# A change to a kernel

A Trainium2 kernel in raw Bass. Each change is traced through the code before it is run; then its result is given, and at the end why.

## The inputs

From the reference program:

~~~python
D_MODEL = 1024
BATCH = 1
SEQ = 2048
DEPTH = 1
DEC_BATCH = 1
DEC_SEQ = 32
PAST_LEN = 4096
CHUNK = 64
Q_BLOCK = 128
FOX_HEADS = 8
FOX_HEAD_DIM = 64
FOX_WIDTH = FOX_HEADS * FOX_HEAD_DIM
GLA_HEADS = 4
GLA_DK = 64
GLA_DV = 128
GLA_KW = GLA_HEADS * GLA_DK
GLA_VW = GLA_HEADS * GLA_DV
GLA_GATE_RANK = 16
GLA_GATE_TEMP = 16.0
MIX_WIDTH = FOX_WIDTH + GLA_VW
D_FF = -(-8 * D_MODEL // (3 * 256)) * 256
EPS = 1e-6
SPLIT_SIZES = (FOX_WIDTH, FOX_WIDTH, FOX_WIDTH, FOX_HEADS,
               GLA_KW, GLA_KW, GLA_VW, GLA_GATE_RANK, GLA_VW)
SPLIT_IDX = tuple(int(s) for s in np.cumsum(SPLIT_SIZES)[:-1])
IN_WIDTH = int(sum(SPLIT_SIZES))
kernel_name = 'fox_gla_parallel_heads_stream_step'
_drawn_inputs = setup_inputs
def setup_inputs(seed: int = 0) -> dict:
    key = jax.random.key(seed)
    ks = jax.random.split(key, 20)
    nrm = lambda k, shape, s=1.0: s * jax.random.normal(k, shape, jnp.float32)
    return {
        'x_prompt': nrm(ks[0], (BATCH, SEQ, D_MODEL)),
        'x_sample': nrm(ks[1], (DEC_BATCH, DEC_SEQ, D_MODEL)),
        'cache_fox_k': nrm(ks[2], (DEPTH, DEC_BATCH, PAST_LEN, FOX_HEADS, FOX_HEAD_DIM)),
        'cache_fox_v': nrm(ks[3], (DEPTH, DEC_BATCH, PAST_LEN, FOX_HEADS, FOX_HEAD_DIM)),
        'cache_fox_logf': jax.nn.log_sigmoid(1.0 + nrm(ks[4], (DEPTH, DEC_BATCH, PAST_LEN, FOX_HEADS))),
        'state_gla': nrm(ks[5], (DEPTH, DEC_BATCH, GLA_HEADS, GLA_DK, GLA_DV), 0.5),
        'norm1_g': 1.0 + nrm(ks[6], (DEPTH, D_MODEL), 0.02),
        'w_in': nrm(ks[7], (DEPTH, D_MODEL, IN_WIDTH), D_MODEL ** -0.5),
        'w_gate2': nrm(ks[8], (DEPTH, GLA_GATE_RANK, GLA_KW), GLA_GATE_RANK ** -0.5),
        'b_gate2': nrm(ks[9], (DEPTH, GLA_KW), 0.1),
        'b_forget': 1.0 + nrm(ks[10], (DEPTH, FOX_HEADS), 0.5),
        'gla_norm_g': 1.0 + nrm(ks[11], (DEPTH, GLA_VW), 0.02),
        'w_out': nrm(ks[12], (DEPTH, MIX_WIDTH, D_MODEL), MIX_WIDTH ** -0.5),
        'norm2_g': 1.0 + nrm(ks[13], (DEPTH, D_MODEL), 0.02),
        'w_gate': nrm(ks[14], (DEPTH, D_MODEL, D_FF), D_MODEL ** -0.5),
        'w_up': nrm(ks[15], (DEPTH, D_MODEL, D_FF), D_MODEL ** -0.5),
        'w_down': nrm(ks[16], (DEPTH, D_FF, D_MODEL), D_FF ** -0.5),
        'final_norm_g': 1.0 + nrm(ks[17], (D_MODEL,), 0.02),
    }
def setup_inputs(seed=0):
    import zlib
    import numpy as np
    out = dict(_drawn_inputs(seed))
    spreads = {}
    factors = {'gla_norm_g': 6.518, 'norm2_g': 4.122, 'final_norm_g': 2.875}
    for name, (base, spread) in spreads.items():
        noise = np.random.default_rng([zlib.crc32(name.encode()), seed]).standard_normal(out[name].shape)
        drawn = base * np.exp(spread * noise) if base else spread * noise
        out[name] = __import__('jax').numpy.asarray(drawn.astype(out[name].dtype))
    for name, factor in factors.items():
        out[name] = (out[name] * factor).astype(out[name].dtype)
    return out
~~~

## The kernel

This version passes the check below. Parts that the changes do not touch are left out, as marked.

~~~python
from contextlib import ExitStack
import numpy as np
import concourse.bass as bass
from concourse import mybir
F32 = mybir.dt.float32
F32R = mybir.dt.float32r
BF16 = mybir.dt.bfloat16
U32 = mybir.dt.uint32
ALU = mybir.AluOpType
ACT = mybir.ActivationFunctionType
AX = mybir.AxisListType
P = 128
D = 1024
KD = D // P
SEQ = 2048
NEW = 32
NTOK = SEQ + NEW
# ... lines 18 to 24 left out
GH = 4
GK = 64
GV = 128
GKW = GH * GK
GVW = GH * GV
# ... lines 30 to 40 left out
SCALE = HD ** -0.5
# ... lines 42 to 49 left out
    def sb(name, shape, dt=F32):
        return ctx.enter_context(nc.sbuf_tensor(name, shape, dt))
    def sem(name):
        sems.append(nc.alloc_semaphore(name))
        return sems[-1]
# ... lines 55 to 81 left out
R_Q, R_GQ, R_GK, R_K, R_F, R_GG = 0, 512, 768, 1024, 1536, 1544
# ... lines 83 to 85 left out
def project(nc, d):
    with ExitStack() as ctx:
        sb, sem, psum = scope(nc, ctx)
# ... lines 89 to 190 left out
        def come(n, b, last):
# ... lines 192 to 302 left out
CH = 128
PJ = PAST // P
def gates(nc, d):
    with ExitStack() as ctx:
        sb, sem, psum = scope(nc, ctx)
        ident = sb("ident_g", [P, P])
        later = sb("later", [P, P])
        ones = sb("ones", [P, 1])
# ... lines 311 to 318 left out
        run = sb("run", [P, 3, NTOK])
# ... lines 320 to 323 left out
        after = sb("after", [P, HEADS])
# ... lines 325 to 408 left out
        def _(dve):
# ... lines 410 to 436 left out
            dve.tensor_tensor_scan(run[0:HEADS, 2, 0:SEQ], ones[0:HEADS].to_broadcast([HEADS, SEQ]), neg[0:HEADS, 2, 0:SEQ],
                                   0.0, ALU.mult, ALU.add).then_inc(c_after, 1)
            dve.tensor_tensor_scan(run[0:HEADS, 2, SEQ:NTOK], ones[0:HEADS].to_broadcast([HEADS, NEW]), neg[0:HEADS, 2, SEQ:NTOK],
                                   0.0, ALU.mult, ALU.add).then_inc(c_after, 1)
            dve.wait_ge(c_after, 3)
            dve.tensor_scalar(fb[:], run[0:HEADS, 2], -1.0 / SCALE, None, ALU.mult).then_inc(biased, 1)
# ... lines 443 to 447 left out
            for g in range(2):
                dve.tensor_tensor_scan(run[:, g], unreset[:], neg[:, g], 0.0, ALU.mult, ALU.add).then_inc(sums, 1)
QT = SEQ // P
NG = 4
GORDER = (3, 2, 1, 0)
# ... lines 453 to 457 left out
def chunk0(u, k):
    before = NG * sum(GORDER[v % 4] + 1 for v in range(u))
# ... lines 460 to 491 left out
def fox_prompt(nc, d):
    with ExitStack() as ctx:
        sb, sem, psum = scope(nc, ctx)
# ... lines 495 to 531 left out
        def _(sp):
            def load_qk(h):
                sp.wait_ge(split_lo, 2 * h + LO_CREDIT)
                sp.dma_start(raw[0:HD, 0], d["zT"][bass.ds(h * HD + R_Q, HD), 0:SEQ]).then_inc(raw_come, 16)
                sp.dma_start(raw[0:HD, 1], d["zT"][bass.ds(h * HD + R_K, HD), 0:SEQ]).then_inc(raw_come, 16)
                sp.dma_start(raw[HD:HD + 1, 1], d["kbias"][bass.ds(h, 1), 0:SEQ]).then_inc(raw_come, 16)
            def load_v(col, b):
                sp.dma_start(va[:, b, :, 0:HD], d["new_v_p"].rearrange("(j p) c -> p j c", p=P)[:, :, bass.ds(col, HD)])\
                    .then_inc(v_come[b], 16)
            def store_pair(pair):
                sp.wait_ge(normed, UNITS * (pair + 1) + NORM_CREDIT)
                sp.sem_inc(pairs, 1)
                sp.dma_start(d["mixf"][0:SEQ, :].rearrange("(j p) c -> p j c", p=P)[:, :, bass.ds(pair * P, P)], osb[:])\
                    .then_inc(stored, 16)
            sp.sem_inc(stored, 16)
# ... lines 547 to 623 left out
        def _(act):
            act.sem_inc(expd, EXP_CREDIT)
            act.sem_inc(pt_full[0], PT_CREDIT)
            def exp(it, u, k, c):
                w = width(u, k, c)
                act.activation(pexp[:, u % 2, k, 512 * c:512 * c + w], ps[:, (chunk0(u, k) + c) % RING, 0:w], ACT.Exp,
                               bias=ntop[:, u % 2, k:k + 1], scale=SCALE).then_inc(expd, 1)
# ... lines 631 to 657 left out
        def _(dve):
            dve.sem_inc(pt_full[1], PT_CREDIT)
            dve.sem_inc(normed, NORM_CREDIT)
            dve.sem_inc(split_lo, LO_CREDIT)
            dve.memset(raw[HD:HD + 1, 0], 1.0).then_inc(ones_set, 1)
            dve.memset(va[:, :, :, HD:HD + 1], 1.0).then_inc(ones_set, 1)
            def score(it, u, k):
# ... lines 665 to 672 left out
                dve.tensor_scalar(ntop[:, u % 2, k:k + 1], top[:], -SCALE, None, ALU.mult).then_inc(ntopped, 1)
# ... lines 674 to 683 left out
            def final(it, u):
# ... lines 685 to 688 left out
                dve.reciprocal(rinv[:], rows[:, :, HD]).then_inc(inverted, 1)
# ... lines 690 to 692 left out
                dve.tensor_tensor(osb[:, NG * G:NG * (G + 1), b * HD:(b + 1) * HD], rows[:, :, 0:HD],
                                  rinv[:].unsqueeze(2).to_broadcast([P, NG, HD]), ALU.mult).then_inc(normed, 1)
# ... lines 695 to 704 left out
KEYS = PAST + NEW
def fox_sample(nc, d):
    with ExitStack() as ctx:
        sb, sem, psum = scope(nc, ctx)
        ident = sb("ident_s", [P, P])
        spread = sb("spread", [NEW, P], BF16)
        mask16 = sb("mask_s", [NEW, NEW], BF16)
        kc = sb("kc", [P, PJ, FOX])
        vc = sb("vc", [P, PJ, FOX])
        kn = sb("kn", [P, HEADS // 2, NEW])
        vn = sb("vn", [NEW, FOX])
# ... lines 716 to 726 left out
        filled, zeroed, q_in, n_in, bias_in = sem("filled_s"), sem("zeroed_s"), sem("q_in"), sem("n_in"), sem("bias_in")
# ... lines 728 to 737 left out
        def _(sp):
            ck = d["cache_fox_k"][0, 0].rearrange("(p j) h c -> p j (h c)", j=PJ)
            cv = d["cache_fox_v"][0, 0].rearrange("(p j) h c -> p j (h c)", j=PJ)
            sp.wait_ge(zeroed, 1)
            for h in range(HEADS):
                g, e = h // 2, h % 2
                col = (h % HG) * NEW
                sp.dma_start(qb[e * HD:(e + 1) * HD, g, col:col + NEW], d["zT"][R_Q + h * HD:R_Q + (h + 1) * HD, SEQ:NTOK]).then_inc(q_in, 16)
# ... lines 746 to 749 left out
            for h in range(HEADS):
# ... lines 751 to 753 left out
                sp.dma_start(d["mixf"][SEQ:NTOK, h * HD:(h + 1) * HD], osb[hh * NEW:(hh + 1) * NEW, g, :]).then_inc(stored, 16)
            sp.wait_ge(stored, 16 * HEADS)
        @block.gpsimd
        def _(pool):
# ... lines 758 to 761 left out
            pool.affine_select(out=spread[:].rearrange("p (h q) -> p h q", q=NEW), in_=spread[:].rearrange("p (h q) -> p h q", q=NEW),
                               compare_op=ALU.not_equal, fill=1.0, base=0, pattern=[[0, HG], [-1, NEW]], channel_multiplier=1).then_inc(filled, 1)
            pool.affine_select(out=mask16[:], in_=mask16[:], compare_op=ALU.is_ge, fill=MASKED, base=0,
                               pattern=[[-1, NEW]], channel_multiplier=1).then_inc(filled, 1)
        @block.tensor
        def _(pe):
# ... lines 768 to 778 left out
            def score(g, c):
# ... lines 780 to 788 left out
                else:
                    pe.wait_ge(n_in, 32)
                    for pr in range(2):
                        pe.matmul(ps[:, bank, 0:NEW], qb[:, 2 * g + pr, :], kn[:, 2 * g + pr, :], start=pr == 0, stop=False)
                    last = pe.matmul(ps[:, bank, 0:NEW], spread[:], mask16[:], start=False, stop=True)
                last.then_inc(scored, 1)
            def turn_exps(g, c):
# ... lines 796 to 799 left out
                for q in range(w):
                    keys = P if c < NCK else NEW
# ... lines 802 to 804 left out
            def times_v(g, c):
# ... lines 806 to 813 left out
                else:
                    pe.matmul(out, pt[0:NEW, n % 2, 0:P], vn[:, vcols], start=False, stop=True).then_inc(o_done, 1)
# ... lines 816 to 829 left out
        def copy_exps(e, copy, g, c):
            n = NPT * g + c
            e.wait_ge(p_turned, n + 1)
            w, keys = (512, P) if c < NCK else (P, NEW)
            copy(pt[0:keys, n % 2, 0:w], ps[0:keys, TP + n % 2, 0:w]).then_inc(pt_full[n % 2], 1)
        @block.scalar
        def _(act):
            for h in range(HEADS):
                g, hh = divmod(h, HG)
                rows = slice(hh * NEW, (hh + 1) * NEW)
                act.dma_start(s[rows, g, 0:PAST], d["pbias"][h, :].partition_broadcast(NEW)).then_inc(bias_in, 16)
                act.dma_start(s[rows, g, PAST:KEYS], d["kbias"][h, SEQ:NTOK].partition_broadcast(NEW)).then_inc(bias_in, 16)
            act.dma_start(kn[:], d["zT"][R_K:R_K + FOX, SEQ:NTOK].rearrange("(g p) t -> p g t", p=P)).then_inc(n_in, 16)
            act.dma_start(vn[:], d["new_v_s"]).then_inc(n_in, 16)
            def exp(g):
                act.wait_ge(ntopped, g + 1)
                act.wait_ge(summed, NPT * (g + 1))
                act.activation(s[:, g], s[:, g], ACT.Exp, bias=ntop[:, g:g + 1], scale=SCALE, accum_out=sums[:, g:g + 1]).then_inc(expd, 1)
# ... lines 848 to 860 left out
        def _(dve):
            dve.memset(qb[:], 0.0).then_inc(zeroed, 1)
# ... lines 863 to 867 left out
            for g in range(NGR):
                copy_keys(NCK * g)
                for c in range(NPT):
# ... lines 871 to 877 left out
                    w = 512 if c < NCK else NEW
                    dve.tensor_tensor(s[:, g, cols], ps[:, SC + n % 2, 0:w], s[:, g, cols], ALU.add).then_inc(summed, 1)
# ... lines 880 to 884 left out
                dve.tensor_scalar(ntop[:, g:g + 1], top[:, g:g + 1], -SCALE, None, ALU.mult).then_inc(ntopped, 1)
            def norm(g):
                dve.wait_ge(expd, g + 1)
                dve.reciprocal(rinv[:, g:g + 1], sums[:, g:g + 1]).then_inc(inverted, 1)
                dve.wait_ge(inverted, g + 1)
                dve.wait_ge(o_done, g + 1)
                for hh in range(HG):
                    rows = slice(hh * NEW, (hh + 1) * NEW)
                    dve.tensor_scalar(osb[rows, g, :], ps[rows, OB_S + g, hh * HD:(hh + 1) * HD], rinv[rows, g:g + 1], None, ALU.mult).then_inc(o_out, 1)
# ... lines 894 to 902 left out
NCH = SEQ // CH
def gla(nc, d):
    with ExitStack() as ctx:
        sb, sem, psum = scope(nc, ctx)
        ident = sb("ident_l", [P, P])
        masks = sb("masks", [P, NL, CH // 2])
        qe = sb("qe", [P, 2, NL + 2, 2, 2, CH])
        kr = sb("kr", [P, 2, 2, CH])
        bs = sb("bs", [P, 2, 2, CH])
        vs = sb("vs", [P, 2, GVW])
        gr = sb("gr", [P, 2, GVW])
        gn = sb("gn", [P, GVW])
        ex = sb("ex", [P, 2, NL + 2, 2, CH])
        ke = sb("ke", [P, 2, NL, 2, CH])
# ... lines 917 to 923 stand in the diff
        og = sb("og", [P, 2, GVW])
# ... lines 925 to 937 stand in the diff
        block = ctx.enter_context(nc.Block())
        CREDIT = 2
        def levels(L):
            return [(l, h) for l, h in enumerate(HALVES) if 2 * h <= L]
        def halved(ap, half):
            names = {3: "p g (n a h) -> p g n a h"}
            return ap.rearrange(names[len(ap.shape)], a=2, h=half)
        @block.sync
        def _(sp):
            for b in range(2):
# ... lines 948 to 981 stand in the diff
                sp.wait_ge(stored[b], 32 * (NCH // 2 + 1 + b))
            sp.wait_ge(st_stored, 32)
        def run(e, front, back, between):
            front(-1, 1, NEW)
            back(-1, 1, NEW)
            between()
# ... lines 988 to 995 stand in the diff
            pool.memset(masks[:], 1.0).then_inc(filled, 1)
            pool.wait_ge(filled, 3)
            n = 3
            for l, half in enumerate(HALVES):
                m = masks[:, l, :].rearrange("p (n h) -> p n h", h=half)
                nb = CH // (2 * half)
                pool.affine_select(out=m, in_=m, compare_op=ALU.is_ge, fill=0.0, base=0,
                                   pattern=[[-2 * half, nb], [0, half]], channel_multiplier=1).then_inc(filled, 1)
                n += 1
                pool.wait_ge(filled, n)
                pool.affine_select(out=m, in_=m, compare_op=ALU.is_ge, fill=0.0, base=half - 1,
                                   pattern=[[2 * half, nb], [0, half]], channel_multiplier=-1).then_inc(filled, 1)
# ... lines 1008 to 1043 stand in the diff
                act.activation(ex[:, b, E_K, :, 0:L], ex[:, b, E_K, :, 0:L], ACT.Exp, scale=1.0 / TEMP).then_inc(decays, 1)
            def back(t, b, L):
                act.wait_ge(p_done, t + 2)
                act.activation(kdt[0:L], ps[0:L, 6, 0:2 * P], ACT.Copy).then_inc(kd_out, 1)
                act.wait_ge(o_done, t + 2)
                act.activation(ov[0:L, b], ps[0:L, 5, :], ACT.Copy, scale=GK ** -0.5).then_inc(o_out, 1)
                act.wait_ge(o_out, t + 2)
                act.wait_ge(stored[b], stored_before(t, b))
                if not isinstance(t, int) or t >= 0:
                    act.wait_ge(o_sq, GH * (t + 1))
                for h in range(GH):
                    act.activation(sq[0:L, h], ov[0:L, b, h * GV:(h + 1) * GV], ACT.Square, accum_out=osq[0:L, b, h:h + 1]).then_inc(o_sq, 1)
            run(act, front, back, lambda: None)
        @block.tensor
        def _(pe):
            pe.wait_ge(filled, 3 + 2 * NL)
            pe.wait_ge(zeroed, 4)
            def back(t, b, L):
                pe.wait_ge(k_ready, 2 * (t + 2))
                pe.wait_ge(q_ready0, t + 2)
                pe.wait_ge(q_ready1, t + 2)
                if not isinstance(t, int) or t >= 0:
                    pe.wait_ge(picked, (t + 1))
                    pe.wait_ge(kd_out, t + 1)
                for l, half in levels(L):
                    for g in range(2):
                        c = (l % 2) * 256 + g * 128
                        pe.matmul(ps[0:L, l // 2, c:c + 128].rearrange("p (e t) -> p e t", e=2)[:, :, 0:L // 2],
                                  ke[:, b, l, g, 0:L],
                                  halved(qe[:, b, l, g, :, 0:L], half)[:, :, :, 1, :], start=True, stop=True)
                for g in range(2):
                    pe.matmul(ps[0:L, 4, g * 256:(g + 1) * 256].rearrange("p (e t) -> p e t", e=2)[:, :, 0:L],
                              kr[:, b, g, 0:L], qe[:, b, Q_RAW, g, :, 0:L], start=True, stop=True)
                for g in range(2):
# ... lines 1078 to 1083 stand in the diff
                    pe.wait_ge(st_new, 4 * (t + 1))
                if not isinstance(t, int) or t >= 0:
                    pe.wait_ge(o_out, t + 1)
                for h in range(GH):
                    g, e = divmod(h, 2)
                    o = ps[0:L, 5, h * GV:(h + 1) * GV]
                    pe.matmul(o, att[0:L, h, 0:L], vs[0:L, b, h * GV:(h + 1) * GV], start=True, stop=False)
                    last = pe.matmul(o, qe[:, b, E_B, g, e, 0:L], st[:, g, :], start=False, stop=True)
                last.then_inc(o_done, 1)
                pe.wait_ge(kd_out, t + 2)
                for g in range(2):
                    last = pe.matmul(ps[:, 7, g * 256:(g + 1) * 256], kdt[0:L, g * P:(g + 1) * P],
                                     vs[0:L, b, g * 256:(g + 1) * 256], start=True, stop=True)
                last.then_inc(kv_done, 1)
            run(pe, lambda t, b, L: None, back, lambda: None)
        @block.vector
        def _(dve):
            dve.sem_inc(gated, CREDIT)
            for b in range(2):
# ... lines 1103 to 1114 stand in the diff
                    dve.tensor_tensor(xh[:, :, :, 1, :], bh[:, :, :, 1, :],
# ... lines 1116 to 1125 stand in the diff
                                  ex[:, b, l0:NL, :, 0:L], ALU.mult).then_inc(k_ready, 1)
                dve.tensor_tensor(kd[:, b, :, 0:L], kr[:, b, :, 0:L], ex[:, b, E_K, :, 0:L], ALU.mult).then_inc(k_ready, 1)
                n = NL + 1 - l0
# ... lines 1129 to 1135 stand in the diff
                    nb = L // (2 * half)
                    c = (l % 2) * 256
                    if i:
                        dve.wait_ge(level_picked, n + i)
                    dve.memset(tick[:], 0.0)
                    dve.copy_predicated(
                        halved(att[0:L, :, 0:L], half)[:, :, :, 1, :],
                        masks[0:L, l:l + 1, 0:L // 2].rearrange("p o (n h) -> p o n h", h=half).to_broadcast([L, GH, nb, half]).bitcast(U32),
                        ps[0:L, l // 2, c:c + 256].rearrange("p (a t) -> p a t", a=GH)[:, :, 0:L // 2].rearrange("p a (n h) -> p a n h", h=half))\
                        .then_inc(level_picked, 1)
                dve.wait_ge(level_picked, n + len(levels(L)))
# ... lines 1147 to 1152 stand in the diff
                    rows = slice(e * GK, (e + 1) * GK)
                    dve.scalar_tensor_tensor(out=st[rows, g, :], in0=st[rows, g, :], scalar=ex[rows, b, E_B, g, L - 1:L],
                                             in1=ps[rows, 7, g * 256 + e * GV:g * 256 + (e + 1) * GV],
                                             op0=ALU.mult, op1=ALU.add).then_inc(st_new, 1)
                dve.wait_ge(o_out, t + 2)
                dve.wait_ge(g_ready, t + 2)
                dve.wait_ge(o_sq, GH * (t + 2))
                dve.wait_ge(stored[b], stored_before(t, b))
                dve.tensor_tensor(og[0:L, b], ov[0:L, b], sg[0:L, b], ALU.mult).then_inc(gated, 1)
# ... lines 1162 to 1168 stand in the diff
        ident = sb("ident_m", [P, P])
        eps = sb("eps_m", [P, 1])
        grow = sb("grow_m", [TT, D])
        wraw = sb("wraw_m", [P, 2, D])
        wsp = sb("wsp_m", [P, 2, KD, D], F32R)
# ... lines 1174 to 1186 left out
        come, x_come = [sem("mix_come0"), sem("mix_come1")], [sem("xm_come0"), sem("xm_come1")]
# ... lines 1188 to 1194 left out
        CREDIT = 2
        def steps(e, pre, first, middle, last):
# ... lines 1197 to 1202 left out
            with e.Fori(0, NT // 2 - 2) as i:
# ... lines 1204 to 1222 left out
        def _(sp):
            for b in range(2):
                sp.sem_inc(stored[b], 32)
            def load_mix(t, b):
                sp.wait_ge(m_turned, t - 1 + CREDIT)
                rows = bass.ds(t * TT, TT)
                sp.dma_start(mix[:, b, 0:FOX], d["mixf"][rows, :]).then_inc(come[b], 16)
                sp.dma_start(mix[:, b, FOX:D], d["mixg"][rows, :]).then_inc(come[b], 16)
                sp.dma_start(gq[:, b], d["gsq"][rows, :]).then_inc(come[b], 16)
            def load_x(t, b, tail=False):
                sp.wait_ge(added, t - 1 + CREDIT)
                if tail:
                    sp.dma_start(xin[0:LAST_PROMPT, b], d["x_prompt"][0, (NT - 1) * TT:SEQ, :]).then_inc(x_come[b], 16)
                    sp.dma_start(xin[LAST_PROMPT:TT, b], d["x_sample"][0]).then_inc(x_come[b], 16)
                else:
                    sp.dma_start(xin[:, b], d["x_prompt"][0, bass.ds(t * TT, TT), :]).then_inc(x_come[b], 16)
            def store(t, b):
                sp.wait_ge(added, t + 1 + CREDIT)
                sp.dma_start(d["x2"][bass.ds(t * TT, TT), :], x2[:, b]).then_inc(stored[b], 16)
                sp.wait_ge(h_low, t + 1 + CREDIT)
                sp.wait_ge(h_high, t + 1 + CREDIT)
                sp.dma_start(d["h2T"][bass.ds(t, 1)].rearrange("o p k t -> (o p) k t"), hT[:, b]).then_inc(stored[b], 16)
# ... lines 1245 to 1256 left out
            with sp.Fori(0, NT // 2 - 2) as i:
                load_mix(2 * i + 3, 1)
                load_x(2 * i + 3, 1)
                store(2 * i, 0)
                load_mix(2 * i + 4, 0)
                load_x(2 * i + 4, 0)
                store(2 * i + 1, 1)
            load_mix(NT - 1, 1)
            load_x(NT - 1, 1, tail=True)
            store(NT - 4, 0)
            store(NT - 3, 1)
            store(NT - 2, 0)
            store(NT - 1, 1)
# ... lines 1270 to 1279 left out
        def _(act):
            act.sem_inc(h_high, CREDIT)
# ... lines 1282 to 1285 left out
            def pre(t, b):
                act.wait_ge(come[b], 24 * (t - b) + 48)
                act.activation(gq[:, b], gq[:, b], ACT.Sqrt, scale=1.0 / GV, bias=eps[0:TT]).then_inc(q_root, 1)
            def first(t, b):
                act.wait_ge(m_turned, t + 1 + CREDIT)
                act.wait_ge(multiplied, t - 1 + CREDIT)
                act.activation(mT[:, b, HI].rearrange("p (a k) t -> p a (k t)", a=2), ps[:, 0:2, 0:4 * TT], ACT.Copy).then_inc(m_hi, 1)
            def middle(t, b):
                act.wait_ge(added, t + 1 + CREDIT)
                act.activation(xn[:, b], x2[:, b], ACT.Square, accum_out=msq[:, b:b + 1]).then_inc(squared, 1)
                act.wait_ge(squared, t + 1)
                act.activation(rms[:, b:b + 1], msq[:, b:b + 1], ACT.Sqrt, scale=1.0 / D, bias=eps[0:TT]).then_inc(rooted, 1)
# ... lines 1298 to 1303 left out
        def _(dve):
            dve.sem_inc(added, CREDIT)
            dve.sem_inc(h_low, CREDIT)
            dve.sem_inc(m_lo, CREDIT)
# ... lines 1308 to 1311 left out
            def pre(t, b):
                dve.wait_ge(q_root, t + 1)
                dve.reciprocal(gq[:, b], gq[:, b]).then_inc(q_inv, 1)
                dve.wait_ge(q_inv, t + 1)
                rows = mix[:, b, FOX:D].rearrange("p (h v) -> p h v", h=GH)
                dve.tensor_tensor(rows, rows, gq[:, b].unsqueeze(2).to_broadcast([TT, GH, GV]), ALU.mult).then_inc(m_ready, 1)
# ... lines 1318 to 1321 left out
            def middle(t, b):
                dve.wait_ge(multiplied, t + 1 + CREDIT)
                dve.wait_ge(stored[b], 16 * (t - b) + 32)
                dve.wait_ge(x_come[b], 8 * (t - b) + (32 if isinstance(t, int) and t == NT - 1 else 16))
                dve.tensor_tensor(x2[:, b].rearrange("p (a c) -> p a c", a=2), ps[0:TT, 2 + 2 * b:4 + 2 * b, :],
                                  xin[:, b].rearrange("p (a c) -> p a c", a=2), ALU.add).then_inc(added, 1)
                dve.wait_ge(rooted, t + 1)
                dve.reciprocal(inv[:, b:b + 1], rms[:, b:b + 1]).then_inc(inverted, 1)
                dve.wait_ge(inverted, t + 1)
                dve.scalar_tensor_tensor(out=xn[:, b], in0=x2[:, b], scalar=inv[:, b:b + 1], in1=grow[:],
                                         op0=ALU.mult, op1=ALU.mult).then_inc(scaled, 1)
# ... lines 1333 to 1338 left out
        def _(pe):
            pe.sem_inc(multiplied, CREDIT)
            pe.sem_inc(m_turned, CREDIT)
            pe.wait_ge(filled, 3)
            def turn(rows, bank0):
                for k in range(KD):
                    last = pe.transpose(ps[:, bank0 + k // 4, (k % 4) * TT:(k % 4 + 1) * TT], rows[:, k * P:(k + 1) * P], ident[0:TT, 0:TT])
                return last
            def first(t, b):
                pe.wait_ge(m_ready, t + 1)
                pe.wait_ge(m_lo, t + CREDIT)
                turn(mix[:, b], 0).then_inc(m_turned, 1)
            def middle(t, b):
                if isinstance(t, int) and t == 0:
                    pe.wait_ge(w_lo, KD)
                pe.wait_ge(m_lo, t + 1 + CREDIT)
                pe.wait_ge(added, t - 1 + CREDIT)
# ... lines 1356 to 1363 left out
            def last(t, b):
                pe.wait_ge(scaled, t + 1)
                pe.wait_ge(h_low, t + CREDIT)
                pe.wait_ge(h_high, t + CREDIT)
                turn(xn[:, b], 6).then_inc(h_turned, 1)
# ... lines 1369 to 1377 left out
def ffn(nc, d):
    with ExitStack() as ctx:
        sb, sem, psum = scope(nc, ctx)
# ... lines 1381 to 1399 left out
        filled, g_in, zeroed = sem("filled_n"), sem("g_in_n"), sem("zeroed_n")
# ... lines 1401 to 1415 left out
        def steps(e, prelude, step, between, final):
            prelude()
            step(0, 0, 0, True, False)
            with e.Fori(0, (NF - 2) // 2) as i:
                step(2 * i + 1, 1, 0, True, True)
                step(2 * i + 2, 0, 0, True, True)
            step(NF - 1, 1, 0, True, True, between)
            step(NF, 0, NF, True, True)
            final(0)
            with e.Fori(0, (NF - 2) // 2) as i:
                step(2 * i + NF + 1, 1, NF, True, True)
                step(2 * i + NF + 2, 0, NF, True, True)
            step(STEPS - 1, 1, NF, True, True)
            step(STEPS, 0, NF, False, True)
            final(1)
        def is_last(u):
            return isinstance(u, int) and u >= STEPS - 1
        @block.sync
        def _(sp):
            for b in range(2):
                sp.sem_inc(y_stored[b], 16)
            wg = d["w_gate"][0].rearrange("(k p) f -> p k f", p=P)
            wu = d["w_up"][0].rearrange("(k p) f -> p k f", p=P)
            def load_gu(u, f):
                for s, w in enumerate((wg, wu)):
                    if not isinstance(u, int) or u:
                        sp.wait_ge(gu_lo, 2 * u - 1 + s)
                    sp.dma_start(wraw[:, s], w[:, :, bass.ds(f * P, P)]).then_inc(gu_come[s], 16)
# ... lines 1444 to 1452 left out
            def step(u, par, off, gu, down, between=None):
                if not is_last(u):
                    load_gu(u + 1, 0 if isinstance(u, int) and u == NF - 1 else u + 1 - off)
                if gu:
                    if not isinstance(u, int) or u:
                        sp.wait_ge(d_lo, u)
                    sp.dma_start(draw[:], d["w_down"][0, bass.ds((u - off) * P, P), :]).then_inc(d_come, 16)
                if between:
                    load_h(1)
# ... lines 1462 to 1465 left out
            def final(half):
# ... lines 1467 to 1469 left out
                for t in range(t0, t0 + HT):
# ... lines 1471 to 1473 left out
                    else:
                        sp.dma_start(d["y_p"][t * TT:SEQ, :], yo[0:LAST_PROMPT, t % 2]).then_inc(y_stored[t % 2], 16)
# ... lines 1476 to 1478 left out
            steps(sp, prelude, step, True, final)
# ... lines 1480 to 1482 left out
        def _(pool):
# ... lines 1484 to 1500 left out
            def step(u, par, off, gu, down, between=None):
                if not is_last(u):
                    for s in range(2):
                        lo_gu(u + 1, 1 - par, s)
                        if between and s:
                            lo_h(1, 0)
                if gu:
                    pool.wait_ge(d_hi, u + 1)
                    pool.tensor_tensor(dsp[:, par, LO], draw[:], dsp[:, par, HI].bitcast(F32), ALU.subtract).then_inc(d_lo, 1)
                if between:
                    for b in range(1, NFB):
                        lo_h(1, b)
            steps(pool, prelude, step, True, lambda half: None)
        @block.scalar
        def _(act):
# ... lines 1516 to 1530 left out
            def step(u, par, off, gu, down, between=None):
                for b in range(NFB):
                    if gu:
                        act.wait_ge(gate_done, NFB * u + b + 1)
                        act.activation(silu[:, (par + b) % 2, 0:FB[b] * TT], ps[:, 2 * ((par + b) % 2), 0:FB[b] * TT], ACT.Exp,
                                       scale=-1.0).then_inc(exp_done, 1)
                    if b < 2 and not is_last(u):
                        hi_gu(u + 1, 1 - par, b)
                    if b == 2 and gu:
                        act.wait_ge(d_come, 16 * (u + 1))
                        act.activation(dsp[:, par, HI], draw[:], ACT.Copy).then_inc(d_hi, 1)
                    if gu:
                        act.wait_ge(a_made, NFB * u + b + 1 + A_CREDIT)
                        act.activation(aT[:, par, HI, cols(b)], a32[:, (par + b) % 2, 0:FB[b] * TT], ACT.Copy).then_inc(a_hi, 1)
                    if between and b:
                        hi_h(1, b - 1)
                if between:
                    hi_h(1, NFB - 1)
            def final(half):
                for t in range(half * HT, (half + 1) * HT):
# ... lines 1551 to 1555 left out
                    act.activation(rms[:, b:b + 1], msq[:, b:b + 1], ACT.Sqrt, scale=1.0 / D, bias=eps[0:TT]).then_inc(rooted, 1)
            steps(act, prelude, step, True, final)
        @block.vector
        def _(dve):
            dve.sem_inc(a_made, A_CREDIT)
            dve.sem_inc(added, ADD_CREDIT)
            dve.memset(yacc[:], 0.0).then_inc(zeroed, 1)
            dve.wait_ge(zeroed, 1)
            dve.wait_ge(g_in, 16)
            def adds(v, slot):
                b = slot // 2
                for i in range(4):
# ... lines 1568 to 1570 left out
                    dve.tensor_tensor(y, ps[:, 4 + i, 0:FB[b] * TT], y, ALU.add).then_inc(added, 1)
            def step(u, par, off, gu, down, between=None):
                for b in range(NFB):
                    w = FB[b] * TT
                    q = (par + b) % 2
                    x = silu[:, q, 0:w]
                    n = NFB * u + b + 1
                    if down:
                        adds(u - 1, 2 * b)
                    if gu:
                        dve.wait_ge(exp_done, n)
                        dve.tensor_scalar(x, x, 1.0, None, ALU.add).then_inc(one_done, 1)
                        dve.wait_ge(one_done, n)
                        dve.reciprocal(x, x).then_inc(inv_done, 1)
                        dve.wait_ge(inv_done, n)
                        dve.tensor_tensor(x, ps[:, 2 * q, 0:w], x, ALU.mult).then_inc(silu_done, 1)
                    if down:
                        adds(u - 1, 2 * b + 1)
                    if gu:
                        dve.wait_ge(silu_done, n)
                        dve.wait_ge(up_done, n)
                        dve.tensor_tensor(a32[:, q, 0:w], ps[:, 2 * q + 1, 0:w], x, ALU.mult).then_inc(a_made, 1)
                        dve.wait_ge(a_hi, n)
                        dve.tensor_tensor(aT[:, par, LO, cols(b)], a32[:, q, 0:w], aT[:, par, HI, cols(b)].bitcast(F32),
                                          ALU.subtract).then_inc(a_lo, 1)
            def final(half):
                for t in range(half * HT, (half + 1) * HT):
# ... lines 1598 to 1601 left out
                    dve.tensor_tensor(rows, ps[0:TT, 2 * b:2 * b + 2, :], rows, ALU.add).then_inc(y_added, 1)
                    if not half:
                        y = yacc[:, :, (t % HT) * TT:(t % HT + 1) * TT]
                        dve.memset(y, 0.0).then_inc(zeroed, 1)
                    dve.wait_ge(rooted, t + 1)
                    dve.reciprocal(inv[:, b:b + 1], rms[:, b:b + 1]).then_inc(inverted, 1)
                    dve.wait_ge(inverted, t + 1)
                    dve.scalar_tensor_tensor(out=yo[:, b], in0=x2[:, b], scalar=inv[:, b:b + 1], in1=grow[:],
                                             op0=ALU.mult, op1=ALU.mult).then_inc(y_done, 1)
                if not half:
                    dve.wait_ge(zeroed, 1 + HT)
            steps(dve, lambda: None, step, True, final)
        @block.tensor
        def _(pe):
# ... lines 1616 to 1644 left out
            def step(u, par, off, gu, down, between=None):
                start = u // NF if isinstance(u, int) and u in (0, NF) else None
                for slot in range(2 * NFB):
                    if gu:
                        gate_up(u, par, slot // 2, slot % 2, start)
                    if down:
                        downs(u - 1, 1 - par, slot)
# ... lines 1652 to 1707 left out
~~~

## The check

Each version is built for the chip and then run in the instruction-level simulator with its race detector on. The run must end, and the outputs must be finite and agree with the reference within bounds. A version can fail by a data race, a semaphore race, a deadlock, NaN or inf, wrong values, a read of memory that it has not written, or a refusal by the build. The simulator fills memory that was never written with NaN and refuses most reads of bytes that still belong to an earlier tile.

## Change 1, to the kernel above

~~~diff
--- before.py
+++ after.py
@@ -917,7 +917,7 @@
         kd = sb("kd", [P, 2, 2, CH])
         kdt = sb("kdt", [P, 2 * P])
         att = sb("att", [P, GH, CH])
-        eg = sb("eg", [P, GVW])
+        eg = sb("eg", [P, 2, GVW])
         sg = sb("sg", [P, 2, GVW])
         ov = sb("ov", [P, 2, GVW])
         sq = sb("sq", [P, GH, GV])
@@ -925,13 +925,17 @@
         osq = sb("osq", [P, 2, GH])
         st = sb("st", [P, 2, GV])
         tick = sb("tick", [P, 1])
+        ones = sb("ones_l", [P, 1])
         ps = psum("ps_gla")
         filled, g_in, zeroed = sem("filled_l"), sem("gn_in"), sem("zeroed")
-        come = [sem("chunk_come0"), sem("chunk_come1")]
+        g_come = [sem("g_come0"), sem("g_come1")]
+        k_come = [sem("k_come0"), sem("k_come1")]
+        vl_come = [sem("vl_come0"), sem("vl_come1")]
+        turns = sem("turns")
         st_in, st_set, st_stored = sem("st_in"), sem("st_set"), sem("st_stored")
         uppers, lowers, decays = sem("uppers"), sem("lowers"), sem("decays")
         k_ready, q_ready0, q_ready1 = sem("k_ready"), sem("q_ready0"), sem("q_ready1")
-        g_exp, g_one, g_inv, g_mul, g_ready = sem("g_exp"), sem("g_one"), sem("g_inv"), sem("g_mul"), sem("g_ready")
+        g_exp, g_log, g_inv, g_mul, g_ready = sem("g_exp"), sem("g_log"), sem("g_inv"), sem("g_mul"), sem("g_ready")
         p_done, kd_out, level_picked, picked = sem("p_done"), sem("kd_out"), sem("level_picked"), sem("picked")
         o_done, kv_done, o_out, o_sq, st_new = sem("o_done"), sem("kv_done"), sem("o_out"), sem("o_sq"), sem("st_new")
         gated, stored = sem("gated"), [sem("stored_l0"), sem("stored_l1")]
@@ -948,34 +952,48 @@
                 sp.sem_inc(stored[b], 32)
             sp.dma_start(gn[:], d["gla_norm_g"].partition_broadcast(P)).then_inc(g_in, 16)
             sp.dma_start(st[:], d["state_gla"][0, 0].rearrange("(g e) k v -> (e k) g v", e=2)).then_inc(st_in, 16)
-            def load(t, b, L, tok):
-                sp.wait_ge(gated, t - 1 + 1 + CREDIT - (0 if L == NEW else 0))
-                sp.wait_ge(zeroed, 4)
+            def load_g(b, L, tok):
+                sp.dma_start(bs[:, b, :, 0:L], d["gsum"][:, bass.ds(tok, L)].rearrange("(g p) t -> p g t", p=P)).then_inc(g_come[b], 16)
+                sp.dma_start(gr[0:L, b], d["zrow"][bass.ds(tok, L), GVW:2 * GVW]).then_inc(g_come[b], 16)
+            def load_k(b, L, tok):
                 for e in range(2):
                     sp.dma_start(qe[e * GK:(e + 1) * GK, b, Q_RAW, :, e, 0:L],
                                  d["zT"][R_GQ:R_GQ + GKW, bass.ds(tok, L)].rearrange("(g e k) t -> e k g t", e=2, k=GK)[e])\
-                        .then_inc(come[b], 16)
-                sp.dma_start(kr[:, b, :, 0:L], d["zT"][R_GK:R_GK + GKW, bass.ds(tok, L)].rearrange("(g p) t -> p g t", p=P)).then_inc(come[b], 16)
-                sp.dma_start(bs[:, b, :, 0:L], d["gsum"][:, bass.ds(tok, L)].rearrange("(g p) t -> p g t", p=P)).then_inc(come[b], 16)
-                sp.dma_start(vs[0:L, b], d["zrow"][bass.ds(tok, L), 0:GVW]).then_inc(come[b], 16)
-                sp.dma_start(gr[0:L, b], d["zrow"][bass.ds(tok, L), GVW:2 * GVW]).then_inc(come[b], 16)
+                        .then_inc(k_come[b], 16)
+                sp.dma_start(kr[:, b, :, 0:L], d["zT"][R_GK:R_GK + GKW, bass.ds(tok, L)].rearrange("(g p) t -> p g t", p=P)).then_inc(k_come[b], 16)
+            def load_v(b, L, tok):
+                sp.dma_start(vs[0:L, b], d["zrow"][bass.ds(tok, L), 0:GVW]).then_inc(vl_come[b], 16)
             def store(t, b, L, tok):
                 sp.wait_ge(gated, t + 2 + CREDIT)
                 sp.dma_start(d["mixg"][bass.ds(tok, L), :], og[0:L, b]).then_inc(stored[b], 16)
                 sp.dma_start(d["gsq"][bass.ds(tok, L), :], osq[0:L, b]).then_inc(stored[b], 16)
-            load(-1, 1, NEW, SEQ)
-            load(0, 0, CH, 0)
-            store(-1, 1, NEW, SEQ)
+            def turn(t, b, before=None):
+                tok = (t + 2) * CH
+                sp.wait_ge(g_mul, t + 2)
+                load_g(b, CH, tok)
+                sp.wait_ge(p_done, t + 2)
+                load_k(b, CH, tok)
+                if before:
+                    store(t - 1, 1 - b, *before)
+                sp.wait_ge(kv_done, t + 2)
+                sp.sem_inc(turns, 1)
+                load_v(b, CH, tok)
+            for b, L, tok in ((1, NEW, SEQ), (0, CH, 0)):
+                load_g(b, L, tok)
+                if b:
+                    sp.wait_ge(zeroed, 4)
+                load_k(b, L, tok)
+                load_v(b, L, tok)
+            turn(-1, 1)
             sp.wait_ge(st_new, 4)
             sp.dma_start(d["st_s"].rearrange("(g p) v -> p g v", p=P), st[:]).then_inc(st_stored, 16)
-            with sp.Fori(0, NCH // 2 - 1) as i:
-                for b in range(2):
-                    t = 2 * i + b
-                    load(t + 1, 1 - b, CH, (t + 1) * CH)
-                    store(t, b, CH, t * CH)
-            load(NCH - 1, 1, CH, (NCH - 1) * CH)
-            store(NCH - 2, 0, CH, (NCH - 2) * CH)
-            store(NCH - 1, 1, CH, (NCH - 1) * CH)
+            turn(0, 0, (NEW, SEQ))
+            with sp.Fori(0, (NCH - 4) // 2) as i:
+                turn(2 * i + 1, 1, (CH, 2 * i * CH))
+                turn(2 * i + 2, 0, (CH, (2 * i + 1) * CH))
+            turn(NCH - 3, 1, (CH, (NCH - 4) * CH))
+            for t in range(NCH - 3, NCH):
+                store(t, t % 2, CH, t * CH)
             sp.wait_ge(st_new, 4 * (NCH + 1))
             sp.dma_start(d["st_p"].rearrange("(g p) v -> p g v", p=P), st[:]).then_inc(st_stored, 16)
             for b in range(2):
@@ -988,8 +1006,8 @@
             skewed(e, NCH, lambda t, b: front(t, b, CH), lambda t, b: back(t, b, CH))
         def stored_before(t, b):
             return 16 * (t - b) + 32 + 32 * b
-        def came(t, b):
-            return 48 * (t - b) + 96 + 96 * b
+        def came(t, b, loads):
+            return 8 * loads * (t - b) + 16 * loads * (1 + b)
         @block.gpsimd
         def _(pool):
             fill_identity(pool, ident, filled)
@@ -1008,36 +1026,48 @@
                 n += 1
                 pool.wait_ge(filled, n)
             pool.wait_ge(g_in, 16)
+            pool.wait_ge(zeroed, 5)
             def front(t, b, L):
-                pool.wait_ge(come[b], came(t, b))
+                pool.wait_ge(g_come[b], came(t, b, 2))
                 if not isinstance(t, int) or t >= 0:
-                    pool.wait_ge(q_ready1, t + 1)
+                    pool.wait_ge(g_ready, t + 1)
                 for l, half in levels(L):
                     bh = halved(bs[:, b, :, 0:L], half)
                     xh = halved(ex[:, b, l, :, 0:L], half)
                     last = pool.tensor_tensor(xh[:, :, :, 0, :], bh[:, :, :, 0, half - 1:half].to_broadcast([P, 2, L // (2 * half), half]),
                                               bh[:, :, :, 0, :], ALU.subtract)
                 last.then_inc(lowers, 1)
-                pool.wait_ge(g_inv, t + 2)
-                pool.tensor_tensor(sg[0:L, b], gr[0:L, b], eg[0:L], ALU.mult).then_inc(g_mul, 1)
-                pool.wait_ge(g_mul, t + 2)
-                pool.tensor_tensor(sg[0:L, b], sg[0:L, b], gn[0:L], ALU.mult).then_inc(g_ready, 1)
                 pool.wait_ge(decays, 2 * (t + 2))
-                pool.wait_ge(g_ready, t + 2)
+                pool.wait_ge(k_come[b], came(t, b, 3))
+                if not isinstance(t, int) or t >= 1:
+                    pool.wait_ge(kv_done, t)
                 l0 = levels(L)[0][0]
                 n = NL + 1 - l0
                 pool.tensor_tensor(qe[GK:P, b, l0:NL + 1, :, 1, 0:L],
                                    qe[GK:P, b, Q_RAW:Q_RAW + 1, :, 1, 0:L].to_broadcast([GK, n, 2, L]),
                                    ex[GK:P, b, l0:NL + 1, :, 0:L], ALU.mult).then_inc(q_ready1, 1)
+                pool.wait_ge(q_ready1, t + 2)
+                pool.wait_ge(g_inv, t + 2)
+                pool.wait_ge(gated, t + CREDIT)
+                pool.tensor_tensor(sg[0:L, b], gr[0:L, b], eg[0:L, b], ALU.mult).then_inc(g_mul, 1)
+                pool.wait_ge(g_mul, t + 2)
+                pool.tensor_tensor(sg[0:L, b], sg[0:L, b], gn[0:L], ALU.mult).then_inc(g_ready, 1)
             run(pool, front, lambda t, b, L: None, lambda: None)
         @block.scalar
         def _(act):
+            act.wait_ge(zeroed, 5)
             def front(t, b, L):
                 l0 = levels(L)[0][0]
-                act.wait_ge(come[b], came(t, b))
-                act.wait_ge(g_ready, t + 1) if not isinstance(t, int) or t >= 0 else None
-                act.activation(eg[0:L], gr[0:L, b], ACT.Exp, scale=-1.0).then_inc(g_exp, 1)
+                act.wait_ge(g_come[b], came(t, b, 2))
+                if not isinstance(t, int) or t >= 1:
+                    act.wait_ge(st_new, 4 * t)
+                    act.wait_ge(g_ready, t)
                 act.activation(ex[:, b, E_B, :, 0:L], bs[:, b, :, 0:L], ACT.Exp, scale=1.0 / TEMP).then_inc(decays, 1)
+                act.activation(eg[0:L, b], gr[0:L, b], ACT.Exp, scale=-1.0).then_inc(g_exp, 1)
+                act.wait_ge(g_exp, t + 2)
+                act.activation(eg[0:L, b], eg[0:L, b], ACT.Ln, bias=ones[0:L]).then_inc(g_log, 1)
+                act.wait_ge(g_log, t + 2)
+                act.activation(eg[0:L, b], eg[0:L, b], ACT.Exp, scale=-1.0).then_inc(g_inv, 1)
                 act.wait_ge(uppers, t + 2)
                 act.wait_ge(lowers, t + 2)
                 act.activation(ex[:, b, l0:NL, :, 0:L], ex[:, b, l0:NL, :, 0:L], ACT.Exp, scale=1.0 / TEMP)
@@ -1078,6 +1108,7 @@
                     last = pe.transpose(ps[0:L, 6, g * P:(g + 1) * P], kd[:, b, g, 0:L], ident[:])
                 last.then_inc(p_done, 1)
                 pe.wait_ge(picked, t + 2)
+                pe.wait_ge(vl_come[b], came(t, b, 1))
                 if isinstance(t, int) and t <= 0:
                     pe.wait_ge(st_set, t + 2)
                 if not isinstance(t, int) or t > 0:
@@ -1103,12 +1134,13 @@
                 dve.memset(qe[:, b], 0.0).then_inc(zeroed, 1)
             dve.memset(att[:], 0.0).then_inc(zeroed, 1)
             dve.memset(ex[:], 0.0).then_inc(zeroed, 1)
+            dve.memset(ones[:], 1.0).then_inc(zeroed, 1)
             dve.wait_ge(st_in, 16)
             dve.wait_ge(filled, 3 + 2 * NL)
             dve.sem_inc(st_set, 1)
             dve.wait_ge(zeroed, 4)
-            def front(t, b, L):
-                dve.wait_ge(come[b], came(t, b))
+            def exponents(t, b, L):
+                dve.wait_ge(g_come[b], came(t, b, 2))
                 for l, half in levels(L):
                     bh = halved(bs[:, b, :, 0:L], half)
                     xh = halved(ex[:, b, l, :, 0:L], half)
@@ -1116,10 +1148,8 @@
                                       bh[:, :, :, 0, half - 1:half].to_broadcast([P, 2, L // (2 * half), half]), ALU.subtract)
                 dve.tensor_tensor(ex[:, b, E_K, :, 0:L], bs[:, b, :, L - 1:L].to_broadcast([P, 2, L]), bs[:, b, :, 0:L],
                                   ALU.subtract).then_inc(uppers, 1)
-                dve.wait_ge(g_exp, t + 2)
-                dve.tensor_scalar(eg[0:L], eg[0:L], 1.0, None, ALU.add).then_inc(g_one, 1)
-                dve.wait_ge(g_one, t + 2)
-                dve.reciprocal(eg[0:L], eg[0:L]).then_inc(g_inv, 1)
+            def decayed(t, b, L):
+                dve.wait_ge(k_come[b], came(t, b, 3))
                 dve.wait_ge(decays, 2 * (t + 2))
                 l0 = levels(L)[0][0]
                 dve.tensor_tensor(ke[:, b, l0:NL, :, 0:L], kr[:, b:b + 1, :, 0:L].to_broadcast([P, NL - l0, 2, L]),
@@ -1129,7 +1159,7 @@
                 dve.tensor_tensor(qe[0:GK, b, l0:NL + 1, :, 0, 0:L],
                                   qe[0:GK, b, Q_RAW:Q_RAW + 1, :, 0, 0:L].to_broadcast([GK, n, 2, L]),
                                   ex[0:GK, b, l0:NL + 1, :, 0:L], ALU.mult).then_inc(q_ready0, 1)
-            def back(t, b, L):
+            def pick(t, b, L):
                 dve.wait_ge(p_done, t + 2)
                 n = 0 if L == NEW else NL * t + len(levels(NEW))
                 for i, (l, half) in enumerate(levels(L)):
@@ -1147,6 +1177,7 @@
                 dve.memset(tick[:], 0.0)
                 dve.copy_predicated(att[0:L, :, 0:L], ident[0:L, 0:L].unsqueeze(1).to_broadcast([L, GH, L]).bitcast(U32),
                                     ps[0:L, 4, :].rearrange("p (a t) -> p a t", a=GH)[:, :, 0:L]).then_inc(picked, 1)
+            def close(t, b, L):
                 dve.wait_ge(kv_done, t + 2)
                 for h in range(GH):
                     g, e = divmod(h, 2)
@@ -1162,7 +1193,22 @@
             def between():
                 dve.wait_ge(st_stored, 16)
                 dve.memset(st[:], 0.0).then_inc(st_set, 1)
-            run(dve, front, back, between)
+            def turn(t, b):
+                exponents(t + 1, 1 - b, CH)
+                pick(t, b, CH)
+                decayed(t + 1, 1 - b, CH)
+                close(t, b, CH)
+            for step in (exponents, decayed, pick, close):
+                step(-1, 1, NEW)
+            between()
+            exponents(0, 0, CH)
+            decayed(0, 0, CH)
+            with dve.Fori(0, NCH // 2 - 1) as i:
+                turn(2 * i, 0)
+                turn(2 * i + 1, 1)
+            turn(NCH - 2, 0)
+            pick(NCH - 1, 1, CH)
+            close(NCH - 1, 1, CH)
 def merge(nc, d):
     with ExitStack() as ctx:
         sb, sem, psum = scope(nc, ctx)
~~~

### Trace

1. Hunks in order.
 - `eg` becomes `[P, 2, GVW]`.
 - `ones_l` is added. `come` splits into `g_come`, `k_come` and `vl_come`, each a pair. `turns` is added, and `g_one` becomes `g_log`.
 - The sync block is rewritten as `load_g` (bs, gr), `load_k` (qe Q_RAW, kr), `load_v` (vs) and `turn`.
 - `came` takes a count of loads.
 - Pool `front` gets new waits, and its gate products move after the qe product.
 - ACT `front` computes the sigmoid as Exp, Ln, Exp.
 - PE waits on `vl_come`.
 - DVE gets a fifth `zeroed` increment, `front` splits into `exponents`/`decayed`, `back` into `pick`/`close`, and it has its own loop.

2. Load counts. `came` = 8·loads·(t−b)+16·loads·(1+b).
 - For `k_come` (3 DMAs, 48 a chunk): t=−1, b=1 gives −48+96=48. t=0 gives 48, t=1 gives 96, t=2 gives 96.
 - `g_come` (2 DMAs): 32, 32, 64, 64.
 - `vl_come`: 16, 16, 32, 32.
 All equal the full increments. The Trainium skill's DMA page warns that two in-flight DMAs on one semaphore can fill each other's count. Does a later load overlap an earlier wait? Reloads follow `g_mul`, `p_done` and `kv_done` of the chunk two before, and each of those lies behind its consumers' waits. Counts hold.

3. Chunks and stores, NCH=16. `turn(t)` loads t+2: turn(−1) loads 1, turn(0) loads 2. The loop of 6 trips runs turns 1 to 12, loading 3 to 14, and turn(13) loads 15. Stores: turn(0) stores −1, turn(1) stores 0, turn(2) stores 1, turn(13) stores 12, and the tail stores 13, 14, 15. Buffer 0 gets 8 stores, 32+256=288, and the final wait is 32·9=288. Buffer 1 gets 9, giving 320=32·10.

4. May `load_g` overwrite bs/gr after only `sp.wait_ge(g_mul, t + 2)`? Pool issues that product after `decays` 2(t+2) and `g_inv` t+2. ACT's second decay follows `uppers` and `lowers`, the last bs reads on DVE and pool. The E_B activation reads bs before that. `g_exp` precedes `g_inv`, and the product itself is the last gr read. Covered.

5. May `load_k` overwrite Q_RAW and kr after `p_done`? PE waits for `k_ready`, `q_ready0` and `q_ready1`, so the DVE and pool readers are done. Its own Q_RAW/kr matmuls precede the transpose that increments, and the PSUM page states that matmuls complete in program order. `load_v` follows `kv_done`, past both vs readers. First loads: qe comes after `zeroed` 4, which includes both qe memsets. bs and gr are never memset, so `load_g` needs no such wait.

6. ex[b] levels, overwritten by `exponents(t)` on DVE and the lowers on pool. Could pool still be reading chunk t−2 when DVE writes? DVE waits for `g_come` of t. That load waited for `g_mul` ≥ t, and pool issues that product after `q_ready1` ≥ t. Could DVE still be in `decayed(t-2)` when pool writes the lowers? `g_come` alone does not show this. Pool also waits for `g_ready` ≥ t+1, which needs the decays of t−1, hence `uppers` of t−1. DVE issues `exponents(t-1)` after `decayed(t-2)`: −1 before 0 in the prologue, and turn(t−3) before turn(t−2) in the loop. DVE is a strict FIFO. Taking t=1: `g_ready` ≥ 2, then decays 4, then `uppers` 2, then `decayed(-1)` is past. Closed.

7. ex E_B and eg on ACT, t≥1: `st_new` ≥ 4t means `close(t-2)` has read its scalar column, because −1 gives 4. `decayed(t-2)` is earlier on DVE. `g_ready` ≥ t closes pool's qe product and eg read of t−2. For t=−1 and 0 the buffers are fresh, and `zeroed` 5 orders ex and ones. The five memset increments are qe twice, att, ex, ones. A wait for 4 still means the first four, all on DVE in order.

8. qe, ke, kd rewrites. Pool waits for `kv_done` ≥ t before its qe write, which lies past PE's E_B matmul of t−2. `decayed(t)` on DVE follows `close(t-2)`, which waited for `kv_done` t. sg: `gated` ≥ t+2 with two credits is exactly the consumer of t−2. At t=−1 and 0 the credit alone satisfies it.

9. att and PSUM. `pick(t)` waits for `p_done` t+2, behind PE's att matmuls of t−1. PE's score banks wait for `picked` t+1, bank 6 for `kd_out` t+1, bank 5 for `o_out` t+1, and bank 7 for `st_new` 4(t+1), or `st_set` at t=0. With close(t) after decayed(t+1), PE may write score banks for t+1 while DVE reads bank 7: different banks. ov[b] is written after `o_done(t)`, which needs `picked(t)`, later on DVE than the gated read of t−2.

10. Deadlock at the start? sync turn(−1) needs `g_mul` 1, `p_done` 1 and `kv_done` 1. Pool's first chunk needs only loads and ACT. PE gets vs from the prologue load, att from `pick(-1)`, and `kd_out` from ACT `back(-1)`. `close(-1)` makes `st_new` 4, sync stores st_s, and `between` passes on `st_stored` 16. No wait looks ahead.

11. Steady state. `exponents(t+1)` needs `g_come` from turn(t−1), which needs turn(t−2) complete: `kv_done` of t−2 and the store of t−3. `decayed(t+1)` needs `k_come` after `p_done(t-1)`, and decays needing pool's lowers of t+1, themselves behind pool `front(t)`, which asks for `gated` of t−2. `skewed` is left out. If it issues front(t+1) before back(t), ACT front(t+1) needs, of `st_new`, that of t−1 only; if after, `close(t)` is not needed by ACT back(t), but `decayed(t+1)` stands before `close(t)` and `pick(t)` before both, and back(t) needs `o_done(t)` and, through `stored[b]`, the store of t−2. Neither closes a cycle. The store of t−2 waits for `close(t-2)`. `close(2)` needs the store of 0, in turn(1) after `p_done` 3. The end: the store of 13 follows `kv_done` 15, while `close(15)` needs it; `close(13)` and `close(14)` do not.

12. DVE trips: 7 loops give turns 0 to 13, then turn(14) prepares 15, then pick/close 15. `level_picked` uses n = 7t+len(levels(NEW)) if NL is 7, unchanged by the split.

13. Values: exp(−ln(1+exp(−g))) is the sigmoid. Each in-place stage waits on its own semaphore. `bias=ones[0:L]` is an SBUF [L,1] operand, legal by the ScalarE page. Gate values of order one do not overflow. Ln and Exp errors are relative and tiny beside any sensible bound. eg grows 2 KiB, so no space sum is called for. `turns` is never waited on, which harms nothing.

14. Forecast: no fault found. The riskiest access is pool's lower-half write to ex[b] against DVE's `decayed(t-2)`. It is closed by `pool.wait_ge(g_ready, t + 1)` through `uppers`. The left-out `skewed` and the Ln accuracy remain small risks. A pass is expected.

Verdict before the run: it passes the check (chance of passing: 84 in 100).

### Result

The version passed the check.

## Why change 1 passed

A near version failed with a data race:

~~~text
RaceCondition: Single-core race (core 0)
WRITE(ex) without proper synchronization with prior op WRITE(ex) which is DVE instruction #1132, but this WRITE is only synchronized with DVE instructions through #1128.
Prior Instruction I-7495 : DVE Memset out=[dt.float32@ex_set:[[4608, 128], [1, 4608]]] mode=Const constant=0  update:S[zeroed]++1
Current Instruction I-6998 :  PL TensorTensor wait:S[g_come1]>=32 out=[dt.float32@ex_set+2816:[[4608, 128], [128, 2], [1, 16]]] in=[dt.float32@bs_set+271:[[512, 128], [128, 2], [0, 16]], dt.float32@bs_set+256:[[512, 128], [128, 2], [1, 16]]] op=AluOpType.subtract 
~~~

From that version to this one:

~~~diff
--- before.py
+++ after.py
@@ -932,4 +932,5 @@
         k_come = [sem("k_come0"), sem("k_come1")]
         vl_come = [sem("vl_come0"), sem("vl_come1")]
+        turns = sem("turns")
         st_in, st_set, st_stored = sem("st_in"), sem("st_set"), sem("st_stored")
         uppers, lowers, decays = sem("uppers"), sem("lowers"), sem("decays")
@@ -976,4 +977,5 @@
                     store(t - 1, 1 - b, *before)
                 sp.wait_ge(kv_done, t + 2)
+                sp.sem_inc(turns, 1)
                 load_v(b, CH, tok)
             for b, L, tok in ((1, NEW, SEQ), (0, CH, 0)):
@@ -1025,4 +1027,5 @@
                 pool.wait_ge(filled, n)
             pool.wait_ge(g_in, 16)
+            pool.wait_ge(zeroed, 5)
             def front(t, b, L):
                 pool.wait_ge(g_come[b], came(t, b, 2))
~~~

The easiest place to break is Pool's first write to `ex`. Before the change, `load` issued every transfer behind `sp.wait_ge(zeroed, 4)`. Pool's `come[b]` wait therefore also proved that `dve.memset(ex[:], 0.0)`, the fourth `zeroed` increment, was done. Now `load_g(1, NEW, SEQ)` is issued before that wait, so `g_come[1]` reaching 32 proves only that `bs` and `gr` landed. In `front(-1, 1, NEW)` Pool then writes lower halves of `ex`, with no `g_ready` wait at t = −1.

`pool.wait_ge(zeroed, 5)` restores the order: the five increments are two for `qe`, then `att`, `ex` and `ones`. The near version lacks that line. Its message names exactly this pair: Pool TensorTensor I-6998, waiting only on `S[g_come1]>=32`, against DVE Memset I-7495, instruction #1132, with Pool synchronized with DVE only through #1128. ACT has its own `zeroed` wait, which does not order Pool. The other difference, `turns`, is never waited on in the printed lines.

The deciding rule, from the message and the code, is that two engines writing the same bytes need a semaphore chain between them. Later chunks are ordered by the waits on `g_come`, `g_ready` and `uppers`.

On a chip. No chip run of this version is shown, and a pass in the simulator leaves that open.

The trace in hindsight. The forecast was right. The decision rested on steps 2 to 12, the counts and buffer reuse. One clause is false: step 10 says that Pool's first chunk needs only loads and ACT, but Pool also stands behind DVE's memsets through `pool.wait_ge(zeroed, 5)`, and behind DVE's `uppers` through ACT's decays. Neither closes a cycle, since DVE issues the memsets before any of its waits and `exponents(-1)` needs nothing of Pool's first chunk. The deciding line is missing, though: step 1 reports only that Pool `front` "gets new waits", step 5 clears the early `load_g` for `bs` and `gr` alone, and step 7 applies `zeroed` 5 to ACT. Pool's first `ex` write against the memset was never tested, and step 14 names the steady-state write as riskiest. Step 11 reasoned around the left-out `skewed`, step 12 took NL as 7 conditionally, and step 13 assumed gate values of order one. The pass settles deadlock and accuracy for the simulator's run.

To carry over. When a load is moved ahead of an initialization wait, check each engine that waits on that load for other buffers whose memset the old wait covered in passing. Here the early load was safe for `bs` and `gr`, but Pool's first write to `ex` needed its own wait.
